# A change to a kernel

A Trainium2 kernel in raw Bass. Each change is traced through the code before it is run; then its result is given, and at the end why.

## The inputs

From the reference program:

~~~python
D_MODEL = 1024
BATCH = 1
SEQ = 256
DEPTH = 2
HEAD_DIM = 64
MLA_HEADS = 6
MLA_NOPE = 64
MLA_ROPE = 32
MLA_V = 64
MLA_Q_RANK = 256
MLA_KV_RANK = 128
ROPE_THETA = 10000.0
MLA_Q_BLOCK = 128
MOBA_HEADS = 6
MOBA_BLOCK = 256
MOBA_TOPK = 3
MOBA_Q_CHUNK = 32
DIL_PATTERNS = ((128, 1), (512, 4), (2048, 16))
DIL_GROUP_HEADS = 4
DIL_HEADS = DIL_GROUP_HEADS * len(DIL_PATTERNS)
N_ALIBI = DIL_HEADS + MOBA_HEADS
N_BRANCHES = 3
D_FF = 2816
NORM_EPS = 1e-6
NEG_INF = -1e30
MLA_IN = MLA_Q_RANK + MLA_KV_RANK + MLA_ROPE
MOBA_IN = 3 * MOBA_HEADS * HEAD_DIM
DIL_IN = 3 * DIL_HEADS * HEAD_DIM
GATE_IN = N_BRANCHES * D_MODEL
IN_COLS = MLA_IN + MOBA_IN + DIL_IN + GATE_IN
MLA_OUT = MLA_HEADS * MLA_V
MOBA_OUT = MOBA_HEADS * HEAD_DIM
DIL_OUT = DIL_GROUP_HEADS * HEAD_DIM
D_MIX = D_MODEL
FOX_HEADS = D_MIX // (4 * HEAD_DIM)
FOX_WIDTH = FOX_HEADS * HEAD_DIM
CONV_CH = D_MIX // 4
CONV_TAPS = 31
NSA_HEADS = D_MIX // (2 * HEAD_DIM)
NSA_WIDTH = NSA_HEADS * HEAD_DIM
def setup_inputs(seed=0):
    out = dict(first_inputs(seed))
    for name, value in second_inputs(seed + 1).items():
        if name != "x":
            out[name + "_2"] = value
    return out
def setup_inputs(seed=0):
    import zlib
    import numpy as np
    out = dict(_drawn_inputs(seed))
    spreads = {}
    factors = {'ffn1_norm': 7.964,
     'mix_norm': 8.0,
     'q_norm': 8.0,
     'kv_norm': 8.0,
     'ffn2_norm': 8.0,
     'final_norm': 5.236,
     'norm_g_2': 5.225,
     'conv_b_2': 5.202,
     'conv_ln_g_2': 8.0,
     'conv_ln_b_2': 8.0,
     'cmp_pe_k_2': 8.0,
     'cmp_pe_v_2': 3.525,
     'final_g_2': 2.736}
    for name, (base, spread) in spreads.items():
        noise = np.random.default_rng([zlib.crc32(name.encode()), seed]).standard_normal(out[name].shape)
        drawn = base * np.exp(spread * noise) if base else spread * noise
        out[name] = jnp.asarray(drawn.astype(out[name].dtype))
    for name, factor in factors.items():
        out[name] = (out[name] * factor).astype(out[name].dtype)
    return out
~~~

## The kernel

This version passes the check below. Parts that the changes do not touch are left out, as marked.

~~~python
from contextlib import ExitStack
import itertools
import math
import numpy as np
import concourse.bass as bass
from concourse import mybir
F = mybir.dt.float32
FR = mybir.dt.float32r
ALU = mybir.AluOpType
ACT = mybir.ActivationFunctionType
AX = mybir.AxisListType.X
DEPTH = 2
FF_T = 22
# ... lines 14 to 20 stand in the diff
NEG = -1e31
QM, KM, VM = 416, 800, 1184
QD, KD, VD = 1568, 2336, 3104
GT = 3872
FQ, FK, FV, FFG, FG = 0, 256, 512, 768, 772
GA, GB, CG = 1028, 1284, 1540
NQ, NKC, NVC, NKS, NVS, NKW, NVW, NGL, NG = 1796, 2308, 2436, 2564, 2692, 2820, 2948, 3076, 3100
# ... lines 28 to 31 left out
def weight_plan():
# ... lines 33 to 43 left out
    for l in range(DEPTH):
# ... lines 45 to 63 left out
    for l in range(DEPTH):
# ... lines 65 to 76 left out
            cols("col2", "w_in_2", l, 8, c)
        rows("fg", "w_in_2", l, range(8), [(FG, 256)], 4)
        for c in [CG, CG + 128]:
            cols("col2", "w_in_2", l, 8, c)
        rows("ng", "w_in_2", l, range(8), [(NG, 512)], 2)
        rows("out", "w_out_2", l, OUT2[0:2], [(0, 1024)], 1)
        rows("pw", "conv_pw_2", l, range(2), [(0, 256)], 2)
# ... lines 84 to 93 stand in the diff
class Engine:
    def __init__(self, sem):
        self.sem, self.count, self.todo, self.seen = sem, 0, [], {}
    def wait(self, *tokens):
        for tok in tokens:
            if tok is None:
                continue
# ... lines 101 to 118 left out
class Ring:
    given = itertools.count(1)
    def __init__(self, items, at=None, free=None, age=None):
        self.items = list(items)
        self.at = list(range(len(self.items))) if at is None else at
        self.free = [None] * len(self.items) if free is None else free
        self.age = [0] * len(self.items) if age is None else age
    def take(self):
        i = min((n for n in self.at if self.free[n] != "taken"), key=lambda n: self.age[n])
        tok, self.free[i] = self.free[i], "taken"
        return i, self.items[i], tok
    def give(self, i, tok):
        self.free[i], self.age[i] = tok, next(Ring.given)
def weave(side, steps, main, main_steps):
    owed, n = 0.0, main_steps / steps
    for weight in side:
        owed += n * (1 if weight is None else weight)
        while owed >= 1:
            owed -= 1
            next(main, None)
    for _ in main:
        pass
def between(gen, other, every):
    for n, w in enumerate(gen):
# ... lines 143 to 146 left out
def pause(n):
    for _ in range(n):
        yield
def until(ready):
    while not ready():
        yield
def drain(gen):
    for _ in gen:
        pass
def build(nc, W, gains, qkg, cst, tab1, tab2, x_in, out, widths, tags):
    ctx = ExitStack()
    with ctx:
        made = {}
        def sb(name, shape, dt=F, c=ctx):
            made[name] = made.get(name, -1) + 1
            return c.enter_context(nc.sbuf_tensor(f"{name}_{made[name]}", shape, dt))
        sem = lambda name: ctx.enter_context(nc.semaphore(name))
        x = sb("x", [128, 2, 1024])
        hh = sb("hh", [128, 8, 256], FR)
        hl = sb("hl", [128, 8, 256], FR)
# ... lines 167 to 173 stand in the diff
        half = sb("half", [128, 4])
        stat = sb("stat", [128, 256])
        mean1 = sb("mean1", [128, 128])
        rsb = sb("rsb", [128, 256])
        idr = sb("idr", [128, 128], FR)
        hide = sb("hide", [128, 128], FR)
        banks = [ctx.enter_context(nc.psum_tensor(f"bank{i}", [128, 512], F)) for i in range(8)]
        ident = kc[:, K_ID:K_ID + 128]
        causal = kc[:, K_CAUSAL:K_CAUSAL + 256]
        xn = wk[:, 0:2048].rearrange("p (t n) -> p t n", t=2)
        pe, act, dve, pool, sp = (Engine(sem(n)) for n in ("s_pe", "s_act", "s_dve", "s_pool", "s_sp"))
        s_raw = [sem(f"s_raw{i}") for i in range(NRAW)]
        s_misc = [sem(f"s_misc{i}") for i in range(6)]
        dma_count = {}
        def load(dst, src, s, *tokens):
            sp.wait(*tokens)
            sp.todo.append(lambda e: e.dma_start(dst, src).then_inc(s, 16))
            dma_count[id(s)] = dma_count.get(id(s), 0) + 16
            return s, dma_count[id(s)]
        bank_free, bank_age = [None] * 8, [0] * 8
        MM, SB, TB, OB, WB, M2, O2, EB, S1, TT, XB = (
            Ring(banks, at, bank_free, bank_age)
            for at in ([0, 1, 2], [3, 4], [5, 6], [7], [0, 1, 2, 3, 4, 7], [0, 1], [7, 2], [0, 1, 4, 2, 7],
                       [3], [5], [6]))
        class Stream:
            def __init__(self):
                self.at = self.split = self.asked = 0
                self.landed, self.parts, self.done_tok, self.raw_free = {}, {}, {}, {}
                self.owed, self.also = [], {}
            def fetch(self, first=NRAW):
                while self.asked < min(len(widths), first) or (
                        self.asked < len(widths) and self.asked - NRAW in self.raw_free):
                    c = self.asked
                    self.asked += 1
                    for f in self.also.pop(c, []):
                        f()
                    i = c % NRAW
                    self.landed[c] = load(raw[i][:, 0:widths[c]], W[c, :, 0:widths[c]], s_raw[i],
                                          self.raw_free.get(c - NRAW))
            def prepare(self, low=None):
                c = self.split
                self.split += 1
                if tags[c] in WHOLE:
                    self.parts[c] = self.landed[c]
                    return
                r, i, w = raw[c % NRAW], c % NSPLIT, widths[c]
                free = self.done_tok.get(c - NSPLIT)
                high = act.op(lambda e: e.activation(whi[i][:, 0:w], r[:, 0:w], ACT.Copy),
                              self.landed[c], free)
                if tags[c] in POOL_LOW and c % 3 == 0:
                    low = pool
                def later():
                    tok = (low or dve).op(lambda e: e.tensor_tensor(wlo[i][:, 0:w], r[:, 0:w],
                                                                    whi[i][:, 0:w].bitcast(F), ALU.subtract),
                                          self.landed[c], high, free)
                    self.parts[c] = [high, tok]
                    self.raw_free[c] = [high, tok]
                    self.fetch()
                self.owed.append(later)
            def lows(self):
# ... lines 234 to 240 stand in the diff
            def next(self, tag):
                c = self.at
# ... lines 243 to 249 stand in the diff
                    self.lows()
                if tag in WHOLE:
                    return c, raw[c % NRAW], None, self.parts[c]
                i = c % NSPLIT
                return c, whi[i], wlo[i], self.parts[c]
            def done(self, c, tok):
                self.done_tok[c] = tok
# ... lines 257 to 259 left out
        st = Stream()
# ... lines 261 to 267 left out
        def tr(dst, src, *tokens, mark=False):
            n = src.shape[0]
            idn = kc[0:n, K_ID:K_ID + n]
            return pe.op(lambda e: e.transpose(dst, src, idn), *tokens, mark=mark)
        def a_copy(dst, src, *tokens):
            return act.op(lambda e: e.activation(dst, src, ACT.Copy), *tokens)
        def a_scaled(dst, src, rs, *tokens):
            return act.op(lambda e: e.activation(dst, src, ACT.Copy, scale=rs), *tokens)
        def v_scaled(dst, src, rs, *tokens):
            return dve.op(lambda e: e.tensor_scalar(dst, src, rs, None, ALU.mult), *tokens)
        def v_copy(dst, src, *tokens):
            return dve.op(lambda e: e.tensor_copy(dst, src), *tokens)
        def a_fn(dst, src, f, *tokens, **kw):
            return act.op(lambda e: e.activation(dst, src, f, **kw), *tokens)
        def tt(eng, dst, a, b, o, *tokens):
            return eng.op(lambda e: e.tensor_tensor(dst, a, b, o), *tokens)
        def ts(eng, dst, a, s1, s2, o1, o2, *tokens):
            if s2 is None:
                return eng.op(lambda e: e.tensor_scalar(dst, a, s1, None, o1), *tokens)
            return eng.op(lambda e: e.tensor_scalar(dst, a, s1, s2, o1, o2), *tokens)
        def stt(dst, a, s, b, o1, o2, *tokens):
            return dve.op(lambda e: e.scalar_tensor_tensor(out=dst, in0=a, scalar=s, in1=b, op0=o1, op1=o2),
                          *tokens)
        def parts_of(hi, lo, src, *tokens):
            h = a_copy(hi, src, *tokens)
            return h, tt(dve, lo, src, hi.bitcast(F), ALU.subtract, h, *tokens)
# ... lines 294 to 297 left out
        def row_group(tag, nk, per, w, a, a_ready, take, hold=1, norm=None, ring=None, fine=False):
# ... lines 299 to 301 left out
            while k < nk:
                held = []
# ... lines 304 to 306 left out
                for t in range(2):
                    for n_, (k0, n, (c, ch, cl, ready)) in enumerate(held):
                        if t == 0 and norm and n_ == hold - 1:
                            norm.second(1)
# ... lines 311 to 317 left out
                        if t == 1:
                            st.done(c, tok)
                            if len(held) > 1:
                                st.ahead(1)
                    if k >= nk:
                        ring.give(got[t][0], take(t, got[t][1], tok))
                    if t == 0:
                        st.lows()
# ... lines 326 to 329 left out
        def col_tile(tag, dst, nk, a, a_ready, *tokens):
            c, ch, cl, ready = st.next(tag)
            for k in range(nk):
# ... lines 333 to 335 left out
                if k == nk // 2 - 1:
                    st.lows()
                    yield None
            st.done(c, tok)
            yield tok
        def col_pair(tag, a, a_ready, take, ring=None):
            ring = ring or MM
            i, bank, free = ring.take()
            for n in range(2):
                for tok in col_tile(tag, bank[:, n * 256:(n + 1) * 256], 8, a, a_ready, free):
                    if tok is None or n == 0:
                        yield
            ring.give(i, take(bank, tok))
            yield
        x_tok = [[None, None], [None, None]]
        def out_rows(tag, nk, a, a_ready, scale, after, order=None, ring=None):
# ... lines 352 to 358 stand in the diff
                for n in range(2):
                    _, bank, free = got[2 * t + n]
                    tok = mm3(bank[:, :], lhs(k, t),
                              (ch[:, n * 512:(n + 1) * 512], cl[:, n * 512:(n + 1) * 512]),
                              at == 0, at == nk - 1, ready, a_ready[k][t] if isinstance(a_ready[k], dict) else a_ready[k], free,
                              mark=(n == 1))
                return tok
            def add(t, tok):
                by, by_tok = scale(t)
                for n in range(2):
                    i, bank, _ = got[2 * t + n]
                    xs = x[:, t, n * 512:(n + 1) * 512]
                    x_tok[t][n] = stt(xs, bank[:, :], by, xs, ALU.mult, ALU.add, tok, by_tok, x_tok[t][n])
                    ring.give(i, x_tok[t][n])
                    after.first(t, n)
            for k in range(nk - held):
                ck = st.next(tag)
                block(0, k, ck)
                st.lows()
                st.done(ck[0], block(1, k, ck))
                yield
            cks = [st.next(tag) for _ in range(held)]
            for n, ck in enumerate(cks):
                tok = block(0, nk - held + n, ck)
                if n == 2:
                    yield
            add(0, tok)
            for n, ck in enumerate(cks):
                tok = block(1, nk - held + n, ck)
                st.done(ck[0], tok)
                if n == 1:
                    after.second(0)
# ... lines 391 to 404 stand in the diff
                hs = slice(h * 512, (h + 1) * 512)
                a = a_fn(scratch[:, t, hs], src[:, t, hs], ACT.Square, *tokens, accum_out=ss[h])
            v = tt(pool, ss[0], ss[0], ss[1], ALU.add, a)
            return a, ss[0], v
        def inverse_root(dst, v, *tokens):
            a = ts(pool, v, v, 1.0 / 1024, EPS, ALU.mult, ALU.add, *tokens)
            return tt(pool, dst, v, half[:, 0:1], ALU.pow, a)
        class Norm:
            count = 0
            xn_free = [None, None]
# ... lines 415 to 421 stand in the diff
                return stat[:, self.col(t) + 2:self.col(t) + 3]
# ... lines 423 to 459 stand in the diff
                    r = inverse_root(self.rs(t), ss, v)
                    r = tt(pool, self.rs(t), self.rs(t), s1[1], ALU.mult, r, r1)
# ... lines 462 to 467 stand in the diff
                    x_tok[t] = [d, d]
            def spread(self):
                i, bank, free = TB.take()
                for t in range(2):
                    tok = tr(bank[:, t * 128:(t + 1) * 128], self.rs(t).broadcast_to([128, 128]), self.rs_tok[t], free,
                             rsb_free[0], mark=(t == 1))
                d = v_copy(rsb[:, :], bank[:, 0:256], tok, rsb_free[0])
                TB.give(i, d)
                return d
        rsb_free = [None]
        class Last:
            def __init__(self):
# ... lines 480 to 486 stand in the diff
                     accum_out=stat[:, col + h:col + h + 1])
                if h == 0:
                    return
                a = act.sem, act.count
                v, rs = stat[:, col:col + 1], stat[:, col + 2:col + 3]
                b = tt(dve, v, v, stat[:, col + 1:col + 2], ALU.add, a)
                b = ts(dve, v, v, 1.0 / 1024, EPS, ALU.mult, ALU.add, b)
# ... lines 494 to 500 stand in the diff
        def h_last():
            return pe.sem, pe.count
        def ffn(norm, after):
            with ExitStack() as c:
                gh = sb("gh", [128, FF_T, 256], FR, c)
                gl = sb("gl", [128, FF_T, 256], FR, c)
                low_tok = [[] for _ in range(FF_T)]
                rows = wk[:, 2048:3072].rearrange("p (t n) -> p t n", t=2)
                silu, both, turned_tok = [None, None], [None, None], [region[0], region[0]]
                def turn_rows(k0, m):
                    for t in range(2):
                        i, bank, free = TB.take()
                        for k in range(m):
                            tok = tr(bank[:, k * 128:(k + 1) * 128], rows[:, t, k * 128:(k + 1) * 128], both[t], free,
                                     mark=(k == m - 1))
                        turned_tok[t] = tok
                        tsl = slice(t * 128, (t + 1) * 128)
                        _, low = parts_of(gh[:, k0:k0 + m, tsl], gl[:, k0:k0 + m, tsl],
                                          bank[:, 0:m * 128].rearrange("p (k n) -> p k n", k=m), tok, region[0])
                        TB.give(i, low)
                        for k in range(k0, k0 + m):
                            low_tok[k].append(low)
                later = None
                for n, (c0, w) in enumerate(FF_GROUPS):
                    def take_gate(t, bank, tok, w=w):
                        silu[t] = a_fn(rows[:, t, 0:w], bank[:, 0:w], ACT.Silu, tok, turned_tok[t], norm.rs_tok[t],
                                       scale=norm.rs(t))
# ... lines 528 to 531 left out
                    gate = row_group("gate", 8, CH // w, w, (hh, hl), norm.ready, take_gate, 1 if n else 4,
# ... lines 533 to 537 left out
                    drain(row_group("up", 8, CH // w, w, (hh, hl), norm.ready, take_up, ring=WB))
                    later = (c0 // 128, w // 128)
                down = out_rows("down", FF_T, (gh, gl), low_tok, lambda t: (norm.rs_half(t), norm.rs_tok[t]), after)
# ... lines 541 to 546 left out
        class Att:
# ... lines 548 to 555 left out
            def scores(self, u):
# ... lines 557 to 559 left out
                at = 0
# ... lines 561 to 578 left out
                u["exp"] = a_fn(buf[:, 0:at], buf[:, 0:at], ACT.Exp, nm, u["den_free"], scale=-1.0, bias=last,
                                accum_out=u["den"])
                u["n"] = at // 128
            def turn(self, u):
                u["pslot"], pt, pfree = self.p.take()
                u["pt"] = pt
                u["got"] = []
                for g in range(0, u["n"], 4):
                    m = min(4, u["n"] - g)
                    i, bank, free = TB.take()
                    for k in range(m):
                        tok = tr(bank[:, k * 128:(k + 1) * 128], u["buf"][:, (g + k) * 128:(g + k + 1) * 128],
                                 u["exp"], free, mark=(k == m - 1))
                    self.n += 1
                    f = v_copy if self.n % 2 else a_copy
                    d = f(pt[:, g * 128:(g + m) * 128], bank[:, 0:m * 128], tok, pfree)
                    TB.give(i, d)
                    u["got"].append(d)
                self.s.give(u["slot"], tok)
# ... lines 598 to 629 left out
        def mixer1(norm, l, after):
            with ExitStack() as c:
# ... lines 632 to 643 left out
                a1 = sb("a1", [128, 2, 416], F, c2)
# ... lines 645 to 657 left out
                for t in range(2):
                    for n, (c0, w) in enumerate(((0, 256), (256, 128))):
                        q = (t * 2 + n) * 3
                        ss, v, rs = (sts[:, q + i:q + i + 1] for i in range(3))
# ... lines 662 to 683 left out
                for t in range(2):
# ... lines 685 to 688 left out
                    _, low = parts_of(ch_[:, :, t * 128:(t + 1) * 128], cl_[:, :, t * 128:(t + 1) * 128],
# ... lines 690 to 756 left out
                        def take(bank, tok, n=n):
                            qk_tok[n] = tt(dve, qk[:, 2 * n:2 * n + 2, :],
                                           bank[:, :].rearrange("p (a b) -> p a b", a=2), rsb2, ALU.mult,
                                           tok, base, rsb_tok)
                            rsb_free[0] = qk_tok[n]
                            return qk_tok[n]
# ... lines 763 to 775 left out
                def group(size, kt0, den_tok, den):
# ... lines 777 to 780 left out
                    def finish(bank, tok, later, t=None):
# ... lines 782 to 787 left out
                        def turn():
                            i, tb, free = TB.take()
                            for k in range(nt):
                                tk = tr(tb[:, k * 128:(k + 1) * 128], aT[:, slot, k * 128:(k + 1) * 128], d, free,
                                        mark=(k == nt - 1))
                            aT_free[slot] = tk
                            tsl = slice(g["t"] * 128, (g["t"] + 1) * 128)
                            _, low = parts_of(bh[:, kt0:kt0 + nt, tsl], bl[:, kt0:kt0 + nt, tsl],
                                              tb[:, 0:w].rearrange("p (k n) -> p k n", k=nt), tk, freed)
                            TB.give(i, low)
                            br_ready[kt0 // 3].append(low)
# ... lines 799 to 802 left out
                col = [16]
# ... lines 804 to 856 left out
                        def take(t, bank, tok, n=n):
                            gate_tok[t, n] = (a_scaled if t else v_scaled)(
                                gates[:, t, n // 2, (n % 2) * 512:(n % 2) * 512 + 512], bank[:, :], norm.rs(t), tok,
                                freed, norm.rs_tok[t])
                            return gate_tok[t, n]
# ... lines 862 to 868 left out
                def sigmoids(hf):
                    hs = slice(hf * 512, hf * 512 + 512)
# ... lines 871 to 873 left out
                def gated(hf, b, t, bank, tok):
                    hs = slice(hf * 512, hf * 512 + 512)
# ... lines 876 to 884 left out
                def turn_merged(hf, toks_):
                    lows = []
                    for t in range(2):
# ... lines 888 to 893 left out
                        _, low = parts_of(hh[:, hf * 4:hf * 4 + 4, tsl], hl[:, hf * 4:hf * 4 + 4, tsl],
# ... lines 895 to 957 left out
        def mixer2_tiles():
            base = region[0]
            new = lambda name, shape, dt=F: sb(name, shape, dt)
            T = {
# ... lines 962 to 986 left out
        def mixer2(norm, l, after, T):
# ... lines 988 to 996 left out
            def pair_parts(high, low, src, *tokens):
                hi = []
# ... lines 999 to 1001 left out
                for g in range(2):
                    p = slice(64 * g, 64 * g + 64)
                    lo = tt(dve, low[p, :, g, :], src[p], high[p, :, g, :].bitcast(F), ALU.subtract, hi[g], *tokens)
# ... lines 1005 to 1099 left out
            def decay():
# ... lines 1101 to 1122 left out
                s1 = ts(pool, ch32, ch32, mk(0), 1.0, ALU.mult, ALU.mult, list(cp))
# ... lines 1124 to 1156 left out
            def tiles():
# ... lines 1158 to 1170 left out
                for kv in range(2):
                    for q in range(4):
                        c_, wr, _, ready = st.next("cmp")
# ... lines 1174 to 1203 left out
            def conv_out():
# ... lines 1205 to 1211 left out
                _, ylow = parts_of(ysh[:, :, :], ysl[:, :, :], cv[:, :, 1, :], d, base)
# ... lines 1213 to 1227 left out
                _, low = parts_of(ysh[:, :, :], ysl[:, :, :], tmp, d)
# ... lines 1229 to 1287 left out
            def scores(u):
# ... lines 1289 to 1294 left out
                mm(dst[:, :, n - 128:n], idr[:, :], hide2, False, False, idr_tok)
                for z, (a, b) in enumerate(rest):
# ... lines 1297 to 1301 left out
                for q in range(2):
                    d = u["den"][q]
                    u["exp"] = a_fn(buf[:, q * n:(q + 1) * n], bank[:, q * n:(q + 1) * n], ACT.Exp, least, tok, sfree,
                                    base, scale=-1.0, bias=nm[:, q:q + 1], accum_out=sm[:, d:d + 1])
                u["group"]["last"]["exp"] = u["exp"]
                ring.give(i, u["exp"])
            turned_n, late = [0], [False]
            def turn(u):
                m = 2 * (u["t"] + 1)
                u["pi"], pt, pfree = pring.take()
                u["pt"] = pt
                i, bank, free = TT.take()
                for k in range(m):
                    tok = tr(bank[:, k * 128:(k + 1) * 128], u["buf"][:, k * 128:(k + 1) * 128], u["exp"], free,
                             mark=(k == m - 1))
                turned_n[0] += 1
                f = v_copy if turned_n[0] % 3 == 0 else a_copy
                u["got"] = f(pt[:, 0:m * 128], bank[:, 0:m * 128], tok, pfree)
                TT.give(i, u["got"])
                sring.give(u["i"], tok)
            def values(u):
# ... lines 1323 to 1326 left out
                for q in range(2):
                    for k in range(n):
                        tok = mm(bank[:, u["col"][q]:u["col"][q] + 64],
                                 u["pt"][:, (q * n + k) * 128:(q * n + k + 1) * 128], u["v"][q][k], k == 0, k == n - 1,
                                 u["got"], free, u["v_ready"], mark=(q == 1 and k == n - 1))
                pring.give(u["pi"], tok)
                toks["v_read"] = tok
                g["left"] -= 1
                if not g["left"]:
                    O2.give(i, g["finish"](bank, tok))
            kct = []
            def compressed():
# ... lines 1339 to 1354 stand in the diff
                        tok = tr(bank[:, (2 * kv + k) * 30:(2 * kv + k + 1) * 30],
                                 hidr[:, kv, k * 128:(k + 1) * 128], toks["gelu"], free, mark=(kv == 1 and k == 1))
                hid_tok = v_scaled(hid[:, :, :], bank[:, 0:120].rearrange("p (a b) -> p a b", a=2), 0.5, tok, base)
                XB.give(i, hid_tok)
                yield from pause(3)
                i, bank, free = XB.take()
                for kv in range(2):
                    w2 = par[:, (PW_W2K, PW_W2V)[kv]:(PW_W2K, PW_W2V)[kv] + 128].rearrange("p (k d) -> p k d", k=2)
                    for g in range(2):
                        for k in range(2):
                            tok = mm(bank[0:15, kv * 128 + g * 64:kv * 128 + (g + 1) * 64],
                                     hid[:, kv, k * 30 + g * 15:k * 30 + (g + 1) * 15], w2[:, k, :],
                                     k == 0, k == 1, hid_tok, free, tab2_tok, mark=(kv == 1 and g == 1 and k == 1))
                d = v_copy(kcv[:, :, :], bank[0:15, 0:256].rearrange("p (a b) -> p a b", a=2), tok, base)
                XB.give(i, d)
                yield from pause(2)
                kc3 = kcv[:, 0, :].rearrange("p (g d) -> p g d", g=2)
                cc = kc[0:15, K_COSC:K_COSC + 8].unsqueeze(1).broadcast_to([15, 2, 8])
                sc = kc[0:15, K_SINC:K_SINC + 8].unsqueeze(1).broadcast_to([15, 2, 8])
# ... lines 1374 to 1377 left out
                r1 = tt(pool, v1, mt[0], mt[1], ALU.subtract, r)
                r2 = tt(pool, v2, mt[2], mt[3], ALU.add, r, r1)
                yield from pause(3)
                i, bank, free = XB.take()
                tok = tr(bank[:, 0:15], kcv[:, 0, :], r2, free, mark=True)
                kct.extend(pair_parts(kch[:, :, 0:15].unsqueeze(1), kcl[:, :, 0:15].unsqueeze(1),
                                      bank[:, 0:15].unsqueeze(1), tok, zero, base))
                XB.give(i, kct[1])
                yield from pause(3)
                i, bank, free = XB.take()
                tok = mm(bank[0:120, 0:128], rep, kcv[:, 1, :], True, True, d, free, mark=True)
                for g in range(2):
                    vb = tt(dve, vbd[:, 4 * g:4 * g + 4, :],
                            bank[0:120, g * 64:(g + 1) * 64].unsqueeze(1).broadcast_to([120, 4, 64]),
                            bd[:, 4 * g:4 * g + 4, :], ALU.mult, tok, base)
                XB.give(i, vb)
                yield from pause(3)
# ... lines 1395 to 1440 left out
            def layer_norm():
# ... lines 1442 to 1457 left out
                va, rs = sm[:, 388:390], sm[:, 390:392]
# ... lines 1459 to 1473 left out
            def nsa_out(t):
# ... lines 1475 to 1484 left out
                _, low = parts_of(qTh[:, :, tsl], qTl[:, :, tsl], bank[:, :].rearrange("p (k n) -> p k n", k=4), tok,
# ... lines 1486 to 1489 left out
            def fox_out():
                lows = []
# ... lines 1492 to 1502 left out
                _, low = parts_of(fqh[:, :, :], fql[:, :, :], bank[:, :].rearrange("p (k n) -> p k n", k=2), tok, read)
# ... lines 1504 to 1531 left out
            def tick():
                owed[0] += 22 / 54
                while owed[0] >= 1 and main_left[0]:
# ... lines 1535 to 1546 left out
            for i in range(n + 3):
# ... lines 1548 to 1552 left out
                if 0 <= i - 2 < n:
                    turn(at_pair[i - 2])
# ... lines 1555 to 1559 left out
            Norm.xn_free = [toks["v_read"]] * 2
            next(finale)
            drain(main)
            while blocks:
# ... lines 1564 to 1567 left out
                    next(ending)
            for z in sides:
                drain(z)
            mixed[4:8] = [nsa_low] * 4
            next(ending)
            drain(finale)
            yield from ending
# ... lines 1575 to 1602 stand in the diff
            if l == 0:
                for n in range(6):
                    ts_ = slice(n * T1_COLS // 6, (n + 1) * T1_COLS // 6)
                    def piece(ts_=ts_):
                        tab_at[0] = load(tab[:, ts_], tab1[:, ts_], s_misc[5])
                    st.also[20 + 7 * n] = [piece]
            run_phase(ffn(cur, nxt))
            tab_tok = tab_at[0]
# ... lines 1611 to 1620 stand in the diff
                for n in range(3):
                    ts_ = slice(n * T2_COLS // 3, (n + 1) * T2_COLS // 3)
# ... lines 1623 to 1639 stand in the diff
        block = ctx.enter_context(nc.Block())
        @block.sync
        def _(e):
            sp.run(e)
        @block.gpsimd
        def _(e):
            pool.run(e)
        @block.scalar
        def _(e):
            act.run(e)
        @block.vector
        def _(e):
            dve.run(e)
        @block.tensor
        def _(e):
# ... lines 1655 to 1657 left out
def constants():
    f = np.float32
    kc = np.zeros((128, K_END), f)
    kc[:, K_ID:K_ID + 128] = np.eye(128)
    q = np.arange(128)[:, None]
    k = np.arange(256)[None, :]
    dist = 128 + q - k
    kc[:, K_CAUSAL:K_CAUSAL + 256] = np.where(dist >= 0, 0, NEG)
    pos = np.arange(256, dtype=f)
    def rot(theta, n, pos):
        inv = f(theta) ** (-np.arange(0, n, 2, dtype=f) / f(n))
        ang = pos[:, None] * inv[None, :]
        return np.cos(ang), np.sin(ang)
    def by_tile(a):
        return a.reshape(2, 128, -1).transpose(1, 0, 2).reshape(128, -1)
    for (c, s), tab in (((K_COS, K_SIN), rot(10000.0, 32, pos)), ((K_COS2, K_SIN2), rot(500000.0, 16, pos))):
        for at, a in zip((c, s), tab):
            a = by_tile(a)
            kc[:, at:at + a.shape[1]] = a
    end = np.arange(15) * 16 + 31
    tq = np.arange(256)[:, None]
    kc[:, K_CM:K_CM + 30] = by_tile(np.where(end[None, :] <= tq, 0, -1e30).astype(f))
    kc[:, K_RV:K_RV + 2] = by_tile((tq >= 31).astype(f))
    cos, sin = rot(500000.0, 16, end.astype(f))
    kc[0:15, K_COSC:K_COSC + 8] = cos
    kc[0:15, K_SINC:K_SINC + 8] = sin
    for h in range(4):
        j = h // 2
        for n, sign in ((0, -1), (1, 1)):
            kc[8 * n + h, K_FM + 0] = sign
            kc[8 * n + 4 + h, K_FM + 1] = sign
        kc[[h, 4 + h], K_FM + 2 + 2 * j] = 1
        kc[[8 + h, 12 + h], K_FM + 3 + 2 * j] = 1
        kc[[8 + h, 12 + h], K_FM + 6 + 2 * h] = 1
        kc[[h, 4 + h], K_FM + 7 + 2 * h] = 1
    slopes = f(2.0) ** (f(-8.0) * np.arange(1, 19, dtype=f) / f(18))
    t1 = np.zeros((128, 18, 256), f)
    for h in range(4):
        for g, (ok, _) in enumerate(((dist <= 128, 1), (dist % 4 == 0, 4), (dist % 16 == 0, 16))):
            t1[:, h * 3 + g] = np.where((dist >= 0) & ok, -8 * slopes[g * 4 + h] * dist, NEG)
    for h in range(6):
        t1[:, 12 + h] = np.where(dist >= 0, -8 * slopes[12 + h] * dist, NEG)
    t2 = np.zeros((128, T2_PAR), f)
# ... lines 1701 to 1706 left out
    return kc, t1.reshape(128, -1), t2
def params(inp, l):
    p = np.zeros((128, PW_COLS), np.float32)
    p[:, PW_TAPS:PW_TAPS + 62] = inp["conv_w_2"][l].reshape(31, 2, 128).transpose(2, 1, 0).reshape(128, 62)
    for at, name in ((PW_B, "conv_b_2"), (PW_G, "conv_ln_g_2"), (PW_LB, "conv_ln_b_2")):
        p[:, at:at + 2] = inp[name][l].reshape(2, 128).T
    for at, name in ((PW_PEK, "cmp_pe_k_2"), (PW_PEV, "cmp_pe_v_2")):
        p[:, at:at + 16] = inp[name][l].reshape(16, 128).T
    for at, name in ((PW_W2K, "cmp_k_w2_2"), (PW_W2V, "cmp_v_w2_2")):
        p[:, at:at + 128] = inp[name][l].reshape(2, 128, 64).transpose(1, 0, 2).reshape(128, 128)
    p[:, PW_FB:PW_FB + 4] = inp["fox_b_2"][l][None, :]
    return p
def kernel(**inputs):
    import concourse.bacc as bacc
    from concourse.bass_utils import run_bass_kernel_spmd
    inp = {k: np.asarray(v) for k, v in inputs.items()}
    plan = weight_plan()
    widths = [sum(p[4] for p in pieces) for _, pieces in plan]
    W = np.zeros((len(plan), 128, CH), np.float32)
    for c, (_, pieces) in enumerate(plan):
        at = 0
# ... lines 1728 to 1737 stand in the diff
        "x_in": inp["x"][0],
    }
    arrays = {k: np.ascontiguousarray(v) for k, v in arrays.items()}
    nc = bacc.Bacc("TRN2", target_bir_lowering=False, num_devices=1)
    aps = {k: nc.dram_tensor(k, v.shape, F, kind="ExternalInput").ap() for k, v in arrays.items()}
    out = nc.dram_tensor("out", (256, 1024), F, kind="ExternalOutput").ap()
    build(nc, **aps, out=out, widths=widths, tags=[t for t, _ in plan])
    r = run_bass_kernel_spmd(nc, [arrays], core_ids=[0])
    return r.results[0]["out"].reshape(1, 256, 1024)
~~~

## The check

Each version is built for the chip and then run in the instruction-level simulator with its race detector on. The run must end, and the outputs must be finite and agree with the reference within bounds. A version can fail by a data race, a semaphore race, a deadlock, NaN or inf, wrong values, a read of memory that it has not written, or a refusal by the build. The simulator fills memory that was never written with NaN and refuses most reads of bytes that still belong to an earlier tile.

## Change 1, to the kernel above

~~~diff
--- before.py
+++ after.py
@@ -14,7 +14,8 @@
 FF_GROUPS = [(0, 512), (512, 512), (1024, 512), (1536, 512), (2048, 512), (2560, 256)]
 CH = 1024
 NRAW = 4
-NSPLIT = 4
+NSPLIT = 5
+HELD = 4
 WHOLE = ("cmp",)
 EPS = 1e-6
 BIG = 3e38
@@ -84,10 +85,10 @@
         rows("out", "w_out_2", l, OUT2[2:], [(0, 1024)], 1)
     return plan
 GAINS = ([(n, l) for l in range(DEPTH) for n in ("ffn1_norm", "mix_norm", "ffn2_norm")]
-         + [("final_norm", None), ("norm_g_2", 0), ("norm_g_2", 1), ("final_g_2", None)])
-K_ID, K_CAUSAL, K_COS, K_SIN, K_COS2, K_SIN2, K_CM, K_RV, K_COSC, K_SINC, K_FM, K_END = (
-    0, 128, 384, 416, 448, 464, 480, 510, 512, 520, 528, 544)
-T1_COLS, T2_COLS = 18 * 256, 1872
+         + [("final_norm", None), ("norm_g_2", 0), ("norm_g_2", 1)])
+K_ID, K_CAUSAL, K_COS, K_SIN, K_COS2, K_SIN2, K_CM, K_RV, K_COSC, K_SINC, K_FM, K_GAIN, K_END = (
+    0, 128, 384, 416, 448, 464, 480, 510, 512, 520, 528, 544, 616)
+T1_COLS, T2_COLS, T2_GAIN = 18 * 256, 1872, 2560
 T2_TRI, T2_BD, T2_R, T2_PAR = 0, 512, 1024, 1152
 PW_TAPS, PW_B, PW_G, PW_LB, PW_PEK, PW_PEV, PW_W2K, PW_W2V, PW_FB, PW_COLS = (
     0, 62, 64, 66, 68, 84, 100, 228, 356, 360)
@@ -167,7 +168,6 @@
         raw = [sb(f"raw{i}", [128, CH]) for i in range(NRAW)]
         whi = [sb(f"whi{i}", [128, CH], FR) for i in range(NSPLIT)]
         wlo = [sb(f"wlo{i}", [128, CH], FR) for i in range(NSPLIT)]
-        gbc = [sb(f"gbc{i}", [128, 1024]) for i in range(2)]
         kc = sb("kc", [128, K_END])
         tab = sb("tab", [128, T1_COLS])
         wk = sb("wk", [128, 3072])
@@ -234,7 +234,7 @@
                 while self.owed:
                     self.owed.pop(0)()
             def ahead(self, n, low=None):
-                while n and self.split < len(widths) and self.split - NSPLIT in self.done_tok:
+                while n and self.split in self.landed and self.split - NSPLIT in self.done_tok:
                     self.prepare(low)
                     self.lows()
                     n -= 1
@@ -243,7 +243,7 @@
                 assert tags[c] == tag, (tags[c], tag, c)
                 self.at += 1
                 self.lows()
-                while self.split < min(len(widths), c + NSPLIT) and (
+                while self.split < c + NSPLIT and self.split in self.landed and (
                         self.split < NSPLIT or self.split - NSPLIT in self.done_tok):
                     self.prepare()
                 if c not in self.parts:
@@ -352,7 +352,7 @@
             ring = ring or WB
             got = [ring.take() for _ in range(4)]
             lhs = a if callable(a) else lambda k, t: [p[:, k, t * 128:(t + 1) * 128] for p in a]
-            held = NSPLIT
+            held = HELD
             def block(t, at, ck):
                 c, ch, cl, ready = ck
                 k = order[at] if order else at
@@ -391,14 +391,6 @@
                 if n < held - 1:
                     st.ahead(1)
             add(1, tok)
-        gain_at = [0]
-        gain_free = [None, None]
-        gain_tok = {}
-        def load_gain():
-            n = gain_at[0]
-            if n < len(GAINS):
-                gain_tok[n] = load(gbc[n % 2][:, :], gains[n], s_misc[n % 2], gain_free[n % 2])
-            gain_at[0] += 1
         def mean_square(col, t, src, scratch, *tokens):
             ss = [stat[:, col + i:col + i + 1] for i in range(2)]
             for h in range(2):
@@ -415,7 +407,7 @@
             def __init__(self, gains=1):
                 self.n, self.gains = Norm.count, gains
                 Norm.count += gains
-                self.row, self.ready, self.rs_tok, self.first_ms = [[None, None], [None, None]], {}, [None, None], {}
+                self.row, self.ready, self.rs_tok = [[None, None], [None, None]], {}, [None, None]
             def col(self, t):
                 return (2 * self.n + t) * 6
             def rs(self, t):
@@ -423,37 +415,40 @@
             def rs_half(self, t):
                 return stat[:, self.col(t) + 3:self.col(t) + 4]
             def first(self, t, h):
-                n, hs = self.n, slice(h * 512, (h + 1) * 512)
-                xs = x[:, t, hs]
+                self.row[t][h] = x_tok[t][h]
+            def turn(self, t, n):
+                i, bank, free = TB.take()
+                for k in range(4):
+                    src = x[:, t, (n * 4 + k) * 128:(n * 4 + k + 1) * 128]
+                    tok = tr(bank[:, k * 128:(k + 1) * 128], src, self.row[t][n], free, mark=(k == 3))
+                for k in range(4):
+                    at = n * 4 + k
+                    if self.gains == 2:
+                        g, g_tok = both_gains[:, at:at + 1], both_tok
+                    else:
+                        g, g_tok = kc[:, K_GAIN + self.n * 8 + at:K_GAIN + self.n * 8 + at + 1], kc_tok
+                    hi, lo = (z[:, at, t * 128:(t + 1) * 128] for z in (hh, hl))
+                    src = bank[:, k * 128:(k + 1) * 128]
+                    high = a_scaled(hi, src, g, tok, g_tok)
+                    low = stt(lo, src, g, hi.bitcast(F), ALU.mult, ALU.subtract, high, g_tok)
+                TB.give(i, low)
+                self.ready[t, n] = low
+                self.turned = tok
+            def squares(self, t):
                 if self.gains == 2:
-                    ss = stat[:, self.col(t) + 4 + h:self.col(t) + 5 + h]
-                    a = a_fn(xn[:, t, hs], xs, ACT.Square, x_tok[t][h], Norm.xn_free[t], accum_out=ss)
-                    self.first_ms[t, h] = a
-                    x_tok[t][h] = tt(dve, xs, xs, gbc[n % 2][:, hs], ALU.mult, a, gain_tok[n])
-                    if t == 1 and h == 1:
-                        gain_free[n % 2] = x_tok[t][h]
-                    n += 1
-                self.row[t][h] = tt(dve, xn[:, t, hs], xs, gbc[n % 2][:, hs], ALU.mult, x_tok[t][h], gain_tok[n],
-                                    Norm.xn_free[t])
-                if t == 1 and h == 1:
-                    gain_free[n % 2] = self.row[t][h]
-            def second(self, t):
-                for n in range(2):
-                    i, bank, free = TB.take()
-                    for k in range(4):
-                        src = xn[:, t, (n * 4 + k) * 128:(n * 4 + k + 1) * 128]
-                        tok = tr(bank[:, k * 128:(k + 1) * 128], src, self.row[t][n], free, mark=(k == 3))
-                    hi = hh[:, n * 4:n * 4 + 4, t * 128:(t + 1) * 128]
-                    lo = hl[:, n * 4:n * 4 + 4, t * 128:(t + 1) * 128]
-                    _, low = parts_of(hi, lo, bank[:, :].rearrange("p (k n) -> p k n", k=4), tok)
-                    TB.give(i, low)
-                    self.ready[t, n] = low
-                Norm.xn_free[t], ss, v = mean_square(self.col(t), t, x, xn, x_tok[t], tok)
+                    s1 = [stat[:, self.col(t) + 4 + h:self.col(t) + 5 + h] for h in range(2)]
+                    for h in range(2):
+                        hs = slice(h * 512, (h + 1) * 512)
+                        a1 = a_fn(xn[:, t, hs], x[:, t, hs], ACT.Square, x_tok[t][h], Norm.xn_free[t], accum_out=s1[h])
+                    for h in range(2):
+                        hs = slice(h * 512, (h + 1) * 512)
+                        x_tok[t][h] = tt(dve, x[:, t, hs], x[:, t, hs], tab[:, T2_GAIN + h * 512:T2_GAIN + (h + 1) * 512],
+                                         ALU.mult, a1, self.turned, tab_at[0])
+                Norm.xn_free[t], ss, v = mean_square(self.col(t), t, x, xn, x_tok[t], Norm.xn_free[t])
                 if self.gains == 1:
                     r = inverse_root(self.rs(t), ss, v)
                 else:
-                    s1 = [stat[:, self.col(t) + 4 + h:self.col(t) + 5 + h] for h in range(2)]
-                    b = tt(pool, s1[0], s1[0], s1[1], ALU.add, self.first_ms[t, 0], self.first_ms[t, 1])
+                    b = tt(pool, s1[0], s1[0], s1[1], ALU.add, a1)
                     r1 = inverse_root(s1[1], s1[0], b)
                     for _ in range(2):
                         v = tt(pool, ss, ss, s1[1], ALU.mult, v, r1)
@@ -462,6 +457,10 @@
                     self.kept = self.kept + [(t, s1[1], r1)] if t else [(t, s1[1], r1)]
                 b = ts(pool, self.rs_half(t), self.rs(t), 0.5, 1.0, ALU.mult, ALU.mult, r)
                 self.rs_tok[t] = b
+            def second(self, t):
+                for n in range(2):
+                    self.turn(t, n)
+                self.squares(t)
             def keep(self):
                 for t, r1, r1_tok in self.kept:
                     d = v_scaled(x[:, t, :], x[:, t, :], r1, r1_tok, x_tok[t], Norm.xn_free[t])
@@ -480,7 +479,7 @@
                 self.n = Norm.count
                 Norm.count += 1
             def first(self, t, h):
-                n, g = self.n, gbc[self.n % 2]
+                n, g = self.n, tab[:, T2_GAIN + 1024:T2_GAIN + 2048]
                 col = (2 * n + t) * 6
                 hs = slice(h * 512, (h + 1) * 512)
                 a_fn(xn[:, t, hs], x[:, t, hs], ACT.Square, x_tok[t][h], Norm.xn_free[t],
@@ -494,7 +493,7 @@
                 b = tt(pool, rs, v, half[:, 0:1], ALU.pow, b)
                 for q in range(2):
                     qs = slice(q * 512, (q + 1) * 512)
-                    x_tok[t][q] = stt(x[:, t, qs], x[:, t, qs], rs, g[:, qs], ALU.mult, ALU.mult, b, gain_tok[n], a)
+                    x_tok[t][q] = stt(x[:, t, qs], x[:, t, qs], rs, g[:, qs], ALU.mult, ALU.mult, b, tab2_tok, a)
                 Last.done = load(out[t * 128:(t + 1) * 128, :], x[:, t, :], s_misc[3], x_tok[t])
             def second(self, t):
                 return
@@ -1339,16 +1338,17 @@
                 yield from until(lambda: "hid" in toks)
                 i, src, tok = toks["hid"]
                 c = math.sqrt(2 / math.pi)
+                yield
                 e = a_fn(hidr[:, :, :], src, ACT.Square, tok, base)
-                yield
+                yield from pause(2)
                 d = ts(dve, hidr[:, :, :], hidr[:, :, :], 0.044715 * c, c, ALU.mult, ALU.add, e)
                 d = tt(dve, hidr[:, :, :], hidr[:, :, :], src, ALU.mult, d)
-                yield
+                yield from pause(2)
                 e = a_fn(hidr[:, :, :], hidr[:, :, :], ACT.Tanh, d)
                 yield from pause(2)
                 toks["gelu"] = stt(hidr[:, :, :], hidr[:, :, :], 1.0, src, ALU.add, ALU.mult, e)
                 M2.give(i, toks["gelu"])
-                yield from pause(2)
+                yield from pause(3)
                 i, bank, free = XB.take()
                 for kv in range(2):
                     for k in range(2):
@@ -1575,28 +1575,26 @@
             region[0] = h_last()
         half_tok = pool.op(lambda e: e.memset(half[:, :], -0.5))
         mean_tok = pool.op(lambda e: e.memset(mean1[:, :], 1.0 / 256))
+        kc_tok = load(kc[:, :], cst, s_misc[3])
         x_tok = [[load(x[:, 0, :], x_in[0:128, :], s_misc[4])] * 2, None]
-        load_gain()
-        kc_tok = load(kc[:, :], cst, s_misc[3])
         st.fetch(2)
         x_tok[1] = [load(x[:, 1, :], x_in[128:256, :], s_misc[2])] * 2
         st.fetch()
-        load_gain()
         pool.wait(half_tok, mean_tok)
         pe.wait(kc_tok, mean_tok)
-        idr_tok = [a_copy(idr[:, :], ident, kc_tok),
-                   ts(dve, hide[:, :], causal[:, 128:256], -1.0, None, ALU.mult, None, kc_tok)]
+        both_gains = stat[:, 240:248]
+        both_tok = tt(pool, both_gains, *(kc[:, K_GAIN + n * 8:K_GAIN + (n + 1) * 8] for n in (6, 7)), ALU.mult, kc_tok)
         cur = Norm()
         for t in range(2):
             for h in range(2):
                 cur.first(t, h)
-            if t == 0:
-                cur.second(0)
-                st.prepare()
-                st.lows()
-                st.prepare()
-                st.lows()
-        load_gain()
+        for n in range(2):
+            cur.turn(0, n)
+            st.prepare()
+            st.lows()
+        cur.squares(0)
+        idr_tok = [a_copy(idr[:, :], ident, kc_tok),
+                   ts(dve, hide[:, :], causal[:, 128:256], -1.0, None, ALU.mult, None, kc_tok)]
         tab2_tok, tab_at = None, [None]
         for l in range(DEPTH):
             nxt = Norm()
@@ -1611,10 +1609,8 @@
             if l == 0:
                 dve.wait(kc_tok)
                 act.wait(kc_tok)
-            load_gain()
             cur, nxt = nxt, Norm()
             run_phase(mixer1(cur, l, nxt))
-            load_gain()
             cur, nxt = nxt, Norm(gains=1 + (l == DEPTH - 1))
             if l == DEPTH - 1:
                 done = dve.sem, dve.count
@@ -1623,17 +1619,17 @@
                     def piece(ts_=ts_):
                         tab_at[0] = load(tab[:, ts_], tab2[:, ts_], s_misc[5], done)
                     st.also[st.asked + 16 + 7 * n] = [piece]
+                for n in range(2):
+                    def piece(n=n):
+                        tab_at[0] = load(tab[:, T2_GAIN + n * 1024:T2_GAIN + (n + 1) * 1024], gains[n], s_misc[5], done)
+                    st.also[st.asked + 37 + 7 * n] = [piece]
             run_phase(ffn(cur, nxt))
             tab2_tok = tab_at[0]
-            load_gain()
-            if l == DEPTH - 1:
-                load_gain()
             cur = nxt
         tiles2 = mixer2_tiles()
         for l in range(DEPTH):
             nxt = Last() if l == DEPTH - 1 else Norm()
             run_phase(mixer2(cur, l, nxt, tiles2))
-            load_gain()
             cur = nxt
         sp.wait(Last.done)
         assert st.at == len(widths)
@@ -1728,10 +1724,12 @@
         for name, l, k, col, w in pieces:
             W[c, :, at:at + w] = inp[name][l][k * 128:(k + 1) * 128, col:col + w]
             at += w
-    gains = np.stack([np.broadcast_to(inp[n] if l is None else inp[n][l], (128, 1024)) for n, l in GAINS])
+    gains = np.stack([np.broadcast_to(inp[n], (128, 1024)) for n in ("final_norm", "final_g_2")])
     qkg = np.stack([np.broadcast_to(np.concatenate([inp["q_norm"][l], inp["kv_norm"][l]]), (128, 384))
                     for l in range(DEPTH)])
     kc, t1, t2 = constants()
+    for n, (name, l) in enumerate(GAINS):
+        kc[:, K_GAIN + n * 8:K_GAIN + (n + 1) * 8] = (inp[name] if l is None else inp[name][l]).reshape(8, 128).T
     arrays = {
         "W": W, "gains": gains, "qkg": qkg, "cst": kc, "tab1": t1,
         "tab2": np.concatenate([t2] + [params(inp, l) for l in range(DEPTH)], axis=1),
~~~

### Trace

1. Hunks in order.
 - `NSPLIT` becomes 5 and `HELD = 4` is new: the `whi`/`wlo` slot count.
 - `GAINS` loses `final_g_2`, `K_GAIN`/`K_END` widen `kc` by 72 columns, and `T2_GAIN = 2560` names columns of `tab`.
 - `gbc` is removed.
 - `ahead` and `next` now test `self.split in self.landed`.
 - `out_rows` uses `HELD`.
 - `load_gain` is removed, with its use of `s_misc[0]` and `s_misc[1]`.
 - `Norm` transposes `x` itself and applies gains after the transpose. `turn`, `squares` and a shorter `second` replace the old code.
 - `Last` takes its gain from `tab`.
 - `compressed` gets longer pauses.
 - The prologue moves the `kc` load first, adds `both_gains = stat[:, 240:248]`, and moves `idr_tok`.
 - Two gain loads onto `s_misc[5]` are added, and the host arrays follow.

2. Space. Two new slots of 1024 fp32 cost 8192 bytes, and removing the two `gbc` tiles returns 8192. `kc` grows by 72*4 = 288 bytes. The total cannot be formed from the printed lines, and the growth is small.

3. Does five split slots against four raw slots break the stream? The prologue `st.fetch(2)` then `st.fetch()` lands 0..3. Two `prepare`/`lows` pairs set `raw_free[0]` and `raw_free[1]`, so 4 and 5 are fetched and `split` is 2.
 - First `next`, c = 0: the limit is 5, so chunks 2, 3 and 4 are prepared. Chunk 4 is in `landed`, reads `raw[0]` and writes `whi[4]`, never used before.
 - Next call, c = 1: `lows` runs the three owed bodies and fetches 6, 7 and 8. Chunk 5 needs `done_tok[0]`, and `whi[0]` waits on that token through `free`.
 - A middle trip: for any c with no `cmp` chunk near it, all chunks below `split` have had their `later` run by the opening `lows`, so chunks up to `split + 3` are landed and c itself cannot be missing.
 - The last trip: chunks past the end are never in `landed`, which replaces the `len(widths)` limit.

 For `cmp` chunks, `raw_free` is set in lines left out (257 to 259). Raw reuse of slot c % 4 still follows `raw_free[c - 4]` in `fetch`.

4. `out_rows` holds four chunks, and `first` gate passes `hold` 4. Four undone chunks fit in five slots: chunk c needs `done_tok[c - 5]`, which lies outside the held four. No build-time KeyError follows.

5. Gain indices. `Norm.count` runs 0 for the first, then 1, 2, 3 for layer 0 and 4, 5, 6 for layer 1. The last has `gains=2`, so the count becomes 8 for the next `Norm` and 9 for `Last`. `GAINS` entries 0 to 5 are ffn1/mix/ffn2 per layer, 6 is `final_norm`, 7 and 8 are `norm_g_2`. Nine times eight is 72, ending at 616 = `K_END`. Host layout `.reshape(8, 128).T` puts feature `at*128 + p` at column `at`, partition p, matching the transposed tile.

6. `both_gains`: `tt(pool, both_gains, *(…), ALU.mult, kc_tok)` unpacks two APs as `a` and `b`, both SBUF, legal on GpSimd. Norm columns reach (2*9+1)*6+5 = 119, so 240 to 247 do not meet them. Other uses of `stat` could only sit in omitted lines. The writer precedes all readers through `both_tok`.

7. Does reading `x` from the tensor engine leave a write-after-read hole? `turn` transposes `x` after `self.row[t][n]`. For one gain the next writer is `add` in `out_rows`, whose `tok` is a later matmul. The Trainium skill's TensorE page states matmuls start and complete in program order, so that completion covers the transposes. For two gains, the in-place multiply names `self.turned` and `a1`, so both readers have finished. `keep` then waits on `x_tok[t]`, which carries that order.

8. Scratch `xn`. In the two-gain case ACT writes it twice. The second pass in `mean_square` waits on `x_tok[t]`, whose DVE multiply waited on `a1`, so the two writes are ordered. Against earlier users of `wk`, the square still waits on `Norm.xn_free[t]`.

9. Two-gain arithmetic. `hh` holds x*g6*g7. `s1[1]` is the root of mean x², `ss` is the mean square of x*g6 times r1 twice, and `rs` is multiplied by r1. This equals the old scaling, since gains and row scalars commute.

10. Operands in `turn`. `a_scaled` reads PSUM with a [128,1] SBUF scale. `stt` has `src` in PSUM and `hi.bitcast(F)` in SBUF, so one PSUM tensor input. `low` waits `high`, so `ready[t, n] = low` covers all four highs. `TB.give(i, low)` covers every reader of the bank.

11. Inside `turn`, can two engines touch one bank at once? ACT's `high` for k = 1 has no wait on DVE's `low` for k = 0, and both read the same bank over all 128 partitions, at disjoint columns. The Trainium skill's PSUM page says a ScalarE read with a VectorE read on one bank and quadrant collides on silicon. The printed parent code does not show this shape: `parts_of` serialises its pair, and `pair_parts` splits by 64 partitions. Both accesses are reads, so no data dependency is unordered. Whether the race detector reports reads against reads is not shown, and the concern stays open.

12. Table loads. At the last ffn the keys are asked+16, 23, 30, 37 and 44. The ffn has 22 + 22 + 22 = 66 chunks, so all five fire before `after.second(0)` near the end of `down`. `tab_at[0]` is then the full total on `s_misc[5]`, and waits ask for that total only. The earlier `tab1` loads completed before, since `tab_tok` and `done` lie between. Columns 2560 to 4607 end exactly at `T1_COLS`, clear of tab2's 1872. Readers of `tab1` are in omitted lines; `done` covers the DVE ones.

13. `Last` waits `tab2_tok`, assigned from `tab_at[0]` after the last ffn, which covers `gains[1]`, that is `final_g_2`. `s_misc[3]` goes 16 for `kc` and 32, 48 for the outputs, and `sp.wait(Last.done)` asks 48.

14. `idr_tok` moves but keeps its tokens, and its consumers run in mixer2. Every early `kc` reader carries `kc_tok`, or follows `pe.wait(kc_tok, mean_tok)`.

15. `compressed`: seven yields instead of four precede `M2.give`, so an M2 bank is held longer. Its rivals' schedule is in omitted lines. Every token in the chain remains.

16. Weighing: no certain fault was found. The riskiest new access is the direct transpose of `x` followed by its in-place multiply, closed by `ALU.mult, a1, self.turned, tab_at[0]`. The remaining risk is the shared-bank read of step 11, a possible bank conflict, then the longer hold of step 15. The forecast is a pass, with B as the likeliest failure.

Verdict before the run: it passes the check (chance of passing: 69 in 100).

### Result

The version failed with a data race.

~~~text
PsumBankConflict: PSUM bank conflict (core 0): DVE READ(bank5) and the earlier Activation READ(bank5) both use PSUM bank 5, partitions 0-31, and nothing orders them: the earlier instruction is Activation instruction #4 and engine DVE is only synchronized with Activation instructions through #1.
Prior Instruction I-2008 : ACT Activation out=[dt.float32r@hh_0_set+768:[[2048, 128], [1, 128]]] in=[dt.float32@bank5_set+384:[[512, 128], [1, 128]], 0, dt.float32@kc_0_set+547:[[616, 128], [1, 1]], 0] func=ActivationFunctionType.Copy  update:S[s_act]++1
Current Instruction I-4544 : DVE TensorScalarPtr wait:S[s_misc3]>=16 out=[dt.float32r@hl_0_set:[[2048, 128], [1, 128]]] in=[dt.float32@bank5_set:[[512, 128], [1, 128]], dt.float32@kc_0_set+544:[[616, 128], [1, 1]], dt.float32@hh_0_set:[[2048, 128], [1, 128]]] op0=AluOpType.mult reverse0=False op1=AluOpType.subtract reverse1=False apply_transpose=False is_tensor_scalar_addr=False is_scalar_tensor_tensor=True is_tensor_tensor_scan=False negate_second_output=False  update:S[s_dve]++1
~~~

## Trying a fix

Step 11 found this: DVE's `low` for k = 0 reads bank5 while Activation #4, the k = 3 `high`, reads it at +384, and DVE has waited only for #1. All four `high` copies must finish before the first `low`.

~~~diff
--- before.py
+++ after.py
@@ -422,4 +422,5 @@
                     src = x[:, t, (n * 4 + k) * 128:(n * 4 + k + 1) * 128]
                     tok = tr(bank[:, k * 128:(k + 1) * 128], src, self.row[t][n], free, mark=(k == 3))
+                parts = []
                 for k in range(4):
                     at = n * 4 + k
@@ -431,4 +432,6 @@
                     src = bank[:, k * 128:(k + 1) * 128]
                     high = a_scaled(hi, src, g, tok, g_tok)
+                    parts.append((hi, lo, src, g, g_tok))
+                for hi, lo, src, g, g_tok in parts:
                     low = stt(lo, src, g, hi.bitcast(F), ALU.mult, ALU.subtract, high, g_tok)
                 TB.give(i, low)
~~~

After the loop `high` is the fourth copy's token, so every DVE read of the bank follows all four Activation reads. `TB.give(i, low)` makes the next transpose into that bank wait for the last `low`, so later Activation reads follow too. Instruction counts and space are unchanged. The remaining risk is a fault the early stop hid, likely in the two-gain path, the table loads or the longer pauses; their printed tokens hold, so a pass is likelier. Chance of passing: 80 in 100.

The patched version passed the check.

The pass confirms that the four-then-four order removes the reported conflict and that no further fault shows in the simulator; the patched version was not run on a chip. The patch cures the fault and keeps all of the change. It gives up the overlap of a `low` with the later `high`s of the same `turn`, which one bank does not allow. No other printed place has the slip. The try's "must finish before the first `low`" is stricter than the rule: the bank's reads would also be ordered if each later `high` waited for the `low` before it.

## Why change 1 failed

The rule that decides the case is on the Trainium skill's PSUM page: two engines conflict per bank and 32-partition quadrant, reads against reads and disjoint columns included. Before the change `parts_of` kept to it: one ACT copy read the whole bank, and the DVE subtraction waited for it.

On a chip, overlapping ScalarE and VectorE reads raise `PSUM_COLLISION` and mostly return wrong data, by that page. Overlap here is likely, because DVE waits only for the first of ACT's four reads; not run.

The trace in hindsight. Step 11 found the shape, but did not count it as a fault: "no data dependency is unordered. Whether the race detector reports reads against reads is not shown".

Following `tok` and `high` by hand would have shown that the missing order is certain. On the first `turn`, ACT counts 1 to 4 are the `high`s and DVE's first wait on ACT asks for 1. The order is missing on every run, so step 16's "no certain fault was found" and "possible bank conflict" were too weak. Its forecast of a pass was false, and so was its ranking of the transpose of `x` with its in-place multiply as the riskiest access, ahead of the shared-bank read.

Step 11's remark that `parts_of` serialises its pair was right, and names what protected the parent.

Step 9 misnames `s1[1]` as the root of mean x²: `inverse_root` raises to the power -0.5, so it holds the inverse root of mean x² plus `EPS`. The step's conclusion about the scaling does not depend on the slip.

The longer M2 hold of step 15 is unchanged in the patched version, which passes with it.

To carry over. When a change makes two engines use one PSUM bank in a loop of column slices, check that waits order every access of one engine against every access of the other in the same bank and 32-partition quadrant, reads against reads and disjoint columns included. One way is to let the second engine's first access wait for the first engine's last one; another is to wait in both directions at each slice.
